# A change to a kernel

A Trainium2 kernel in raw Bass. Each change is traced through the code before it is run; then its result is given, and at the end why.

## The inputs

From the reference program:

~~~python
D_MODEL = 1024
BATCH = 1
SEQ = 512
DEPTH = 1
CTX_LEN = 256
GRID_W = 64
NA_HEADS = 8
HEAD_DIM = 64
NA_WIDTH = NA_HEADS * HEAD_DIM
NA_WIN_ROWS = 8
NA_WIN_COLS = 16
GM_GROUPS = 8
GM_CHUNK = 128
GM_WIDTH = D_MODEL // 2
GM_GROUP_DIM = GM_WIDTH // GM_GROUPS
PEER_HEADS = 8
PEER_N_KEYS = 128
PEER_EXPERTS = PEER_N_KEYS * PEER_N_KEYS
PEER_TOPK = 16
PEER_QDIM = 256
PEER_HALF = PEER_QDIM // 2
PEER_BLOCK = 128
ADA_CHUNKS = 6
EPS = 1e-6
NEG_INF = -1e30
IN_SPLITS = (NA_WIDTH, 2 * NA_WIDTH, 3 * NA_WIDTH, 3 * NA_WIDTH + GM_WIDTH,
             3 * NA_WIDTH + 2 * GM_WIDTH, 3 * NA_WIDTH + 2 * GM_WIDTH + D_MODEL)
IN_COLS = 3 * NA_WIDTH + 2 * GM_WIDTH + 2 * D_MODEL
ATT_HEADS = 8
ATT_KV_HEADS = 2
ATT_HEAD_DIM = 64
ATT_GROUP = ATT_HEADS // ATT_KV_HEADS
WINDOW = 128
ATT_BLOCK = 128
RET_HEADS = 4
RET_KEY_DIM = 128
RET_VAL_DIM = 256
RET_CHUNK = 128
D_FF = -(-8 * D_MODEL // (3 * 256)) * 256
ATT_Q_W = ATT_HEADS * ATT_HEAD_DIM
D_IN = sum(IN_WIDTHS)
def setup_inputs(seed=0):
    out = dict(first_inputs(seed))
    for name, value in second_inputs(seed + 1).items():
        if name != "x":
            out[name + "_2"] = value
    return out
def setup_inputs(seed=0):
    import zlib
    import numpy as np
    out = dict(_drawn_inputs(seed))
    spreads = {}
    factors = {'ctx': 4.958,
     'c_ctx': 3.24,
     'ada_b': 2.836,
     'norm1_g': 8.0,
     'norm2_g': 41.071,
     'na_rpb': 36.061,
     'gm_ln_g': 23.683,
     'gm_bs': 8.0,
     'final_g': 4.511,
     'norm_mix_2': 3.615,
     'att_sinks_2': 64.0,
     'ret_gn_gain_2': 8.0,
     'norm_ffn_2': 12.054,
     'final_norm_2': 8.012}
    for name, (base, spread) in spreads.items():
        noise = np.random.default_rng([zlib.crc32(name.encode()), seed]).standard_normal(out[name].shape)
        drawn = base * np.exp(spread * noise) if base else spread * noise
        out[name] = __import__('jax').numpy.asarray(drawn.astype(out[name].dtype))
    for name, factor in factors.items():
        out[name] = (out[name] * factor).astype(out[name].dtype)
    return out
~~~

## The kernel

This version passes the check below. Parts that the changes do not touch are left out, as marked.

~~~python
from contextlib import ExitStack
import concourse.bass as bass
from concourse import mybir
F32 = mybir.dt.float32
FR = mybir.dt.float32r
U32 = mybir.dt.uint32
ALU = mybir.AluOpType
ACT = mybir.ActivationFunctionType
AX_X = mybir.AxisListType.X
P = 128
D = 1024
KB = D // P
S = 512
TB = S // P
CTX = 256
R = 4
# ... lines 17 to 19 left out
NH = 8
# ... lines 21 to 27 left out
G0 = {}
NT = 0
for _name, _n in PARTS:
    G0[_name] = NT
# ... lines 32 to 34 left out
COLS = {}
_c = 0
for _name, _n in [("n1", 8), ("n2", 8), ("fin1", 8), ("mix2", 8), ("ffn2", 8), ("fin2", 8), ("adab", 48), ("lng", 4),
                  ("gn", 8), ("sink", 8), ("slope", 8)]:
    COLS[_name] = (_c, _c + _n)
    _c += _n
NCOL = _c
# ... lines 42 to 48 stand in the diff
        self.n, self.reg, self.per = start, None, 0
    def add(self, k=1):
        self.n += k
        return self
    def at(self, back=0):
# ... lines 54 to 56 left out
    def leave(self, times):
        assert self.n - self.first == self.per, (self.n - self.first, self.per)
        self.n, self.reg = self.first + self.per * times, None
def chain_loop(eng, tally, times, per, body):
    with eng.Fori(0, times) as i:
# ... lines 62 to 64 left out
def build(nc, A, out):
    with ExitStack() as ctx:
        def sem(name):
            return ctx.enter_context(nc.semaphore(name))
        def allocator(stack):
            return lambda name, shape, dt=F32: stack.enter_context(nc.sbuf_tensor(name, shape, dt))
        sb = allocator(ctx)
        wraw = sb("wraw", [P, R, KB, P])
        whi = sb("whi", [P, R, KB, P], FR)
        wlo = sb("wlo", [P, R, KB, P], FR)
        X = sb("X", [P, KB, S])
        HH = sb("HH", [P, KB, S], FR)
        HL = sb("HL", [P, KB, S], FR)
        T = sb("T", [P, KB, S])
        cols = sb("cols", [P, NCOL])
        mod = sb("mod", [P, 48, 2])
        gsc = sb("gsc", [P, 3, KB])
        ident = sb("ident", [P, P])
# ... lines 83 to 95 stand in the diff
        a2 = allocator(s2)
        QT = a2("QT", [P, 4, S])
        KT = a2("KT", [P, 4, S + CTX])
        VV = a2("VV", [P, 6, S])
# ... lines 100 to 109 stand in the diff
        E = a3("E", [P, 2, 2, WIN])
        PT = a3("PT", [P, 2, 6, P])
        wmask = a3("wmask", [P, HD])
        mx = a3("mx", [P, 3, 3])
        s3.close()
        s2.close()
        SS = T[:, :, :].rearrange("p a b -> p (a b)")[:, 0:2304].rearrange("p (u n) -> p u n", u=3)
        s2 = ExitStack()
        a2 = allocator(s2)
        SG = a2("SG", [P, 16, S])
# ... lines 120 to 129 left out
        a1 = allocator(m1)
# ... lines 131 to 134 left out
        s2 = ExitStack()
# ... lines 136 to 146 left out
        s2 = ExitStack()
# ... lines 148 to 153 left out
        QP = GS[:, 0, :, :].rearrange("p a b -> p (a b)").rearrange("p (n t) -> p n t", t=S)
# ... lines 155 to 159 left out
        a1 = allocator(m1)
# ... lines 161 to 166 left out
        a1 = allocator(m1)
        ATH = a1("ATH", [P, 4, S], FR)
        ATL = a1("ATL", [P, 4, S], FR)
        OT = a1("OT", [P, 8, S])
        s2 = ExitStack()
# ... lines 172 to 177 left out
        AV = a2("AV", [P, 4, P])
        s2.close()
        flat = T[:, :, :].rearrange("p a b -> p (a b)")
        AS = flat[:, 768:1536].rearrange("p (u n) -> p u n", u=3)
# ... lines 182 to 186 left out
        s2 = ExitStack()
# ... lines 188 to 192 left out
        m1.close()
        hid = ExitStack()
        a1 = allocator(hid)
        FH = a1("FH", [P, FB, S], FR)
        FL = a1("FL", [P, FB, S], FR)
        hid.close()
        bank = [ctx.enter_context(nc.psum_tensor(f"bank{b}", [P, S], F32)) for b in range(8)]
        act_dram = nc.dram_tensor("act_dram", (P, P, S), F32).ap()
        gate_dram = nc.dram_tensor("gate_dram", (8, P, P, 64), F32).ap()
        w_in = [sem(f"w_in{s}") for s in range(R)]
        w_hi = sem("w_hi")
        w_lo = sem("w_lo")
# ... lines 205 to 212 stand in the diff
        r_pv = sem("r_pv")
        ctx_in = sem("ctx_in")
        late_in = sem("late_in")
        keys_in = sem("keys_in")
        alibi_in = sem("alibi_in")
        dec_in = sem("dec_in")
        bias_in = [sem(f"bias_in{b}") for b in range(2)]
        silu_c = sem("silu_c")
# ... lines 221 to 228 left out
        gsc_ready = sem("gsc_ready")
# ... lines 230 to 282 left out
        def col(name, k, rows=slice(0, P)):
            a, b = COLS[name]
            return cols[rows, a + k:a + k + 1]
        def bc(ap, axis, n):
            dims = [list(x) for x in ap.ap]
            dims.insert(axis, [0, n])
            return bass.AP(tensor=ap.tensor, offset=ap.offset, ap=dims)
        def evac_before(g):
            return g if g <= G0["V"] else g - COUNT["V"]
# ... lines 292 to 315 stand in the diff
            for g in range(R):
# ... lines 317 to 331 stand in the diff
                    load_w(i * 4 + (G0["pa"] + u), u)
            gu0 = G0["U"] + 4 * TB * U_LEAD
            def store_g(b, buf):
                sp.wait_ge(g_evac, b * 16 + 16)
                sp.dma_start(gate_dram[b, :, :, :].rearrange("i j t -> i (j t)"),
                             GS[:, buf, :, :].rearrange("p j t -> p (j t)")).then_inc(g_out[buf], 16)
            for u in range(8):
                load_w(gu0 + u, u % R)
            for u in range(4):
                load_w(gu0 + 8 + u, u % R)
# ... lines 342 to 358 left out
            def load_ag(j, slot, peeled=False):
                if not peeled:
                    sp.wait_ge(pw_lo, j - R + 1)
                sp.dma_start(AJ[:, slot, :], act_dram[j, :, :]).then_inc(ag_in[slot], 16)
                sp.dma_start(GJ[:, slot, :, :], gate_dram[:, :, j, :].rearrange("b i t -> i b t"))\
                    .then_inc(ag_in[slot], 16)
            for b in range(2):
                sp.wait_ge(g_out[b], 64)
            for u in range(R):
                sp.wait_ge(act_out[u % 2], 16 * (u // 2 + 1))
# ... lines 369 to 371 left out
            for b in range(2):
                sp.wait_ge(act_out[b], 16 * 64)
# ... lines 374 to 381 left out
            for kb in range(KB):
                sp.wait_ge(out_rdy, kb + 1)
                sp.dma_start(out[:, kb, :], T[:, kb, :]).then_inc(out_done, 16)
            sp.wait_ge(out_done, 16 * KB)
        @block.gpsimd
        def _(pool):
# ... lines 388 to 393 left out
            def los(g0, n):
# ... lines 395 to 397 left out
                if n >= 8:
                    with pool.Fori(0, n // 4) as i:
                        for u in range(4):
                            lo(i * 4 + (g0 + u), u)
# ... lines 402 to 413 stand in the diff
                    for r in range(2):
                        L = 15 * 127
                        skewed = bass.AP(tensor=A["rpb"].tensor, offset=(2 * pair + hh) * L + (1 - r) * 127 + 63,
                                         ap=[[8 * L - 1, 64], [127, 14], [1, 64]])
                        pool.dma_start(E[64 * r:64 * r + 64, b, hh, :].rearrange("p (m k) -> p m k", k=64), skewed)\
                            .then_inc(bias_in[b], 16)
                if pair == 0:
                    pool.dma_start(wmask[:, :], A["wmask"]).then_inc(late_in, 16)
            los(15, G0["gates"] - 15)
            pool.wait_ge(at_lo, 32)
            pool.dma_start(wsT[:, :, :], A["wsT"]).then_inc(late_in, 16)
            pool.dma_start(bsb[:, :, :], A["bs"]).then_inc(late_in, 16)
            los(G0["gates"], G0["wq"] - G0["gates"] + 3)
            pool.wait_ge(n_lo, 3 * KB)
            pool.dma_start(keysT, A["keys"]).then_inc(keys_in, 16)
# ... lines 429 to 431 left out
            pool.dma_start(alibi, A["alibi"]).then_inc(alibi_in, 16)
            for h in range(4):
                if h:
                    pool.wait_ge(r_sd, 4 * h)
                pool.dma_start(DEC, A["dec"][h, :, :]).then_inc(dec_in, 16)
            los(G0["rg"] + 3, NT - G0["rg"] - 3)
        @block.scalar
        def _(act):
            def hi(g, slot, turns, peeled=False):
                act.wait_ge(w_in[slot], turns)
                if not peeled:
                    act.wait_ge(tile_done, g - R + 1)
                nc.scalar.activation(whi[:, slot, :, :].rearrange("p k c -> p (k c)"),
                                     wraw[:, slot, :, :].rearrange("p k c -> p (k c)"), ACT.Copy).then_inc(w_hi, 1)
            def ahead(g0, u, i=None):
                t = g0 + u + 3
                if i is None:
                    if t < NT:
                        hi(t, t % R, 16 * (t // R + 1), peeled=t < R)
                else:
                    hi(i * 4 + t, t % R, i * 16 + 16 * (t // R + 1))
# ... lines 453 to 456 left out
            def norm_squares(src, width, ready=None, block_ready=None):
                for kb in range(KB):
# ... lines 459 to 463 left out
                    nc.scalar.activation(T[:, kb, 0:width], src[:, kb, :], ACT.Square).then_inc(n_sq, 1)
            def norm_root(width, b=4):
                norms[0] += 1
                act.wait_ge(n_sum, norms[0])
                nc.scalar.activation(rms[:, 0:width], bank[b][:, 0:width], ACT.Sqrt, bias=eps[:, 0:1], scale=1.0 / D)\
                    .then_inc(n_root, 1)
            def norm_apply(width, gain, shift, H):
                for kb in range(KB):
                    done_blocks[0] += 1
                    act.wait_ge(n_scaled, done_blocks[0])
                    kw = {} if shift is None else {"bias": shift(kb)}
                    nc.scalar.activation(T[:, kb, 0:width], T[:, kb, 0:width], ACT.Identity, scale=gain(kb), **kw)\
# ... lines 476 to 483 stand in the diff
            for g in range(3):
# ... lines 485 to 495 stand in the diff
                    act.wait_ge(at_av, it * 16 + (n - 1))
                b = n % 2
                nc.scalar.activation(PT[:, b, 0:4, :].rearrange("p k q -> p (k q)"), bank[2 * b][:, :], ACT.Copy)\
                    .then_inc(at_pt, 1)
                nc.scalar.activation(PT[:, b, 4:6, :].rearrange("p k q -> p (k q)"), bank[2 * b + 1][:, 0:256],
                                     ACT.Copy).then_inc(at_pt, 1)
            def at1_hi(n, it):
# ... lines 503 to 505 left out
                nc.scalar.activation(YAH[r, bass.ds(it * 2 + pair, 1), a * P:(a + 1) * P]
                                     .rearrange("p o q -> p (o q)"),
                                     bank[2 * (n % 2) + 1][r, 256:384], ACT.Copy).then_inc(at_hi, 1)
            with act.Fori(0, 2) as it:
                for n in range(16 + 3):
                    if n < 16:
                        act.wait_ge(at_masked, it * 16 + (n + 1))
                        nc.scalar.activation(SS[:, n % 3, :], SS[:, n % 3, :], ACT.Exp, bias=mx[:, n % 3, 0:1],
                                             accum_out=mx[:, n % 3, 1:2]).then_inc(at_exp, 1)
# ... lines 515 to 534 left out
                    tile_ready(i * 4 + (G0["gates"] + u))
                    nc.scalar.activation(SG[:, bass.ds(i * 4 + u, 1), :].rearrange("p o t -> p (o t)"),
                                         bank[u][:, :], ACT.Sigmoid).then_inc(tile_evac, 1)
            for b in range(4):
                act.wait_ge(gm_y, b + 1)
                nc.scalar.activation(YBH[:, b, :], MX[:, b, :], ACT.Copy).then_inc(gm_hi, 1)
            for u in range(8):
                ahead(G0["pa"], u)
                if u >= 4:
                    for k in range(2):
                        kb = 2 * (u - 4) + k
                        act.wait_ge(mg_m, kb + 1)
                        nc.scalar.activation(HH[:, kb, :], T[:, kb, :], ACT.Copy).then_inc(mg_hi, 1)
# ... lines 548 to 552 left out
            with act.Fori(0, 4) as i:
                for u in range(4):
                    ahead(G0["wq"], u, i)
                    tile_ready(i * 4 + (G0["wq"] + u))
                    nc.scalar.activation(QP[:, bass.ds(i * 4 + u, 1), :].rearrange("p o t -> p (o t)"),
                                         bank[u][:, :], ACT.Copy).then_inc(tile_evac, 1)
            for n in range(16):
                act.wait_ge(sc_done, n + 1)
                nc.scalar.activation(SC[:, n // 4, 4 * (n % 4):4 * (n % 4) + 4, :].rearrange("p n k -> p (n k)"),
                                     bank[4 + n % 4][:, :], ACT.Copy).then_inc(sc_evac, 1)
# ... lines 563 to 652 left out
            with act.Fori(0, 2) as it:
                for n in range(16 + 3):
                    if n < 16:
                        at2_sink(n, it)
                        nc.scalar.activation(AS[:, n % 3, :], AS[:, n % 3, :], ACT.Exp, bias=amx[:, n % 3, 0:1],
                                             accum_out=amx[:, n % 3, 1:2]).then_inc(at_exp, 1)
# ... lines 659 to 672 left out
            for k in range(8):
                ahead(G0["rg"], k)
                tile_ready(G0["rg"] + k)
                nc.scalar.activation(T[:, k, :], bank[(G0["rg"] + k) % R][:, :], ACT.Silu).then_inc(tile_evac, 1)
                act.wait_ge(rg_mul, k + 1)
                nc.scalar.activation(RH[:, k, :], T[:, k, :], ACT.Copy).then_inc(rg_hi, 1)
# ... lines 679 to 691 left out
            for k in range(8):
# ... lines 693 to 696 left out
                nc.scalar.activation(HH[:, k, :], T[:, k, :], ACT.Copy).then_inc(mg_hi, 1)
# ... lines 698 to 703 left out
            def ffn_body(i, peeled):
                for u in range(4):
# ... lines 706 to 713 left out
                    else:
                        act.wait_ge(ff_mul, i * 2 + (u // 2 + 1))
                        nc.scalar.activation(FH[:, bass.ds(i * 2 + u // 2, 1), :].rearrange("p o t -> p (o t)"),
                                             T[:, u // 2, :], ACT.Copy).then_inc(tile_evac, 1)
# ... lines 718 to 730 left out
        def _(pe):
# ... lines 732 to 738 left out
            def columns(g, slot, e, xh=HH, xl=HL, first=False, split=None):
# ... lines 740 to 743 left out
                for kb in range(KB):
                    if split:
                        pe.wait_ge(split[0], split[1] + kb + 1)
                    mm = three(bank[slot][:, :], whi[:, slot, kb, :], wlo[:, slot, kb, :], xh[:, kb, :], xl[:, kb, :],
                               kb == 0, kb == KB - 1)
                return mm
            def rows(b0, slot, part, xh, xl, blocks):
                wh = whi[:, slot, :, :].rearrange("p k c -> p (k c)")
                wl = wlo[:, slot, :, :].rearrange("p k c -> p (k c)")
                for b in range(blocks):
                    for k in range(2):
                        x = (slice(0, P), 2 * part + k, slice(b * P, (b + 1) * P))
                        w = (slice(0, P), slice(k * S, (k + 1) * S))
                        mm = three(bank[b0 + b][:, :], xh[x], xl[x], wh[w], wl[w], part == 0 and k == 0,
                                   part == 3 and k == 1)
                return mm
            def rows_one(out_, slot, xh, xl, blocks):
                for b in range(blocks):
                    for kb in range(KB):
                        mm = three(out_[:, b * P:(b + 1) * P], xh[:, kb, b * P:(b + 1) * P],
                                   xl[:, kb, b * P:(b + 1) * P], whi[:, slot, kb, :], wlo[:, slot, kb, :],
                                   kb == 0, kb == KB - 1)
                return mm
            blocks = [0]
            def norm_sum(width, b=4):
                for kb in range(KB):
                    blocks[0] += 1
                    pe.wait_ge(n_sq, blocks[0])
# ... lines 772 to 793 stand in the diff
            for u in range(4):
                columns(G0["k"] + u, u, G0["k"] + u)
                for kb in range(KB):
                    mm = three(bank[4 + u][:, 0:CTX], whi[:, u, kb, :], wlo[:, u, kb, :], CH[:, kb, :], CL[:, kb, :],
                               kb == 0, kb == KB - 1)
                mm.then_inc(tile_done, 1)
            pe.wait_ge(tile_evac, G0["v"])
            for u in range(4):
                pe.wait_ge(w_lo, G0["v"] + u + 1)
                rows(0, u, u, HH, HL, TB)
# ... lines 804 to 816 left out
            def at1_turn(n, it):
# ... lines 818 to 822 left out
                for k in range(6):
                    o = bank[2 * b + k // 4][:, (k % 4) * P:(k % 4 + 1) * P]
                    mm = pe.transpose(o, SS[:, n % 3, k * P:(k + 1) * P], ident[:, :])
                mm.then_inc(at_t, 1)
            def at1_values(n, it):
# ... lines 828 to 830 left out
                for k in range(6):
                    mm = pe.matmul(bank[2 * b + 1][64 * hh:64 * hh + 64, 256:384],
                                   VV[:, k, (4 * it + 2 * pair + hh) * HD:(4 * it + 2 * pair + hh + 1) * HD], PT[:, b, k, :], start=(k == 0), stop=(k == 5))
                mm.then_inc(at_av, 1)
# ... lines 835 to 844 left out
                columns(G0["gu"] + u, u, G0["gu"] + u).then_inc(tile_done, 1)
            for u in range(4):
                pe.wait_ge(w_lo, G0["gv"] + u + 1)
                rows(4, u, u, HH, HL, TB).then_inc(tile_done, 1)
            with pe.Fori(0, 4) as i:
# ... lines 850 to 862 stand in the diff
                                   GV[:, tb, 64 * g:64 * g + 64], wsT[:, g, :], start=True, stop=True)
            mm.then_inc(gm_mix, 1)
            def narrow(g, slot, e, xh, xl):
                tile_wait(g, e)
                for half in range(2):
                    for kb in range(4):
                        k = 4 * half + kb
                        mm = three(bank[slot + 4 * half][:, :], whi[:, slot, k, :], wlo[:, slot, k, :], xh[:, kb, :],
                                   xl[:, kb, :], kb == 0, kb == 3)
                mm.then_inc(tile_done, 1)
# ... lines 873 to 893 left out
            for n in range(16):
# ... lines 895 to 897 left out
                for k in range(4):
                    hp = 4 * quad + k
                    mm = pe.matmul(bank[4 + quad][:, k * P:(k + 1) * P], QP[:, hp, tb * P:(tb + 1) * P],
                                   keysT[:, hp, :], start=True, stop=True)
                mm.then_inc(sc_done, 1)
            def u_tile(g, slot):
                columns(g, slot, g).then_inc(tile_done, 1)
            for tb in range(TB):
# ... lines 906 to 913 left out
                for k in range(3):
                    mm = pe.transpose(bank[4][:, k * P:(k + 1) * P], sel3[:, k, :], ident[:, :])
                mm.then_inc(tk_tr, 1)
            pe.wait_ge(tk_it, TB)
            def gate_group(q, n, half, peeled=False):
# ... lines 919 to 922 left out
                for e in range(4):
                    s = 4 * half + e
                    pe.matmul(b[:, e * P:(e + 1) * P], A1[:, s, :], B1[:, s, :], start=True, stop=False)
                    mm = pe.matmul(b[:, e * P:(e + 1) * P], A2[:, s, :], B1[:, s, :], start=False, stop=True)
                mm.then_inc(g_done, 1)
# ... lines 928 to 940 left out
            def add_up(slot, xh, xl, first, last):
                for kb in range(KB):
                    mm = three(bank[kb][:, :], whi[:, slot, kb, :], wlo[:, slot, kb, :], xh, xl, first, last)
                mm.then_inc(tile_done, 1)
# ... lines 945 to 965 left out
            for h in range(2):
                if h:
                    pe.wait_ge(tile_evac, evac_before(G0["rv"]))
                for u in range(4):
                    pe.wait_ge(w_lo, G0["rv"] + 4 * h + u + 1)
                    rows(4 - 4 * h, u, u, HH, HL, TB).then_inc(tile_done, 1)
            tile_wait(G0["av"], G0["rv"] + 4 - e0 + 3)
            rows_one(bank[4], 0, HH, HL, TB).then_inc(tile_done, 1)
            columns(G0["ak"], 1, G0["ak"] - e0).then_inc(tile_done, 1)
            pe.wait_ge(tile_evac, evac_before(G0["rg"]))
            def at2_scores(n, it):
# ... lines 977 to 980 left out
                rr = slice(64 * r, 64 * r + 64)
# ... lines 982 to 984 left out
            def at2_turn(n, it):
# ... lines 986 to 989 left out
                for k in range(2):
                    mm = pe.transpose(bank[2 * b][:, k * P:(k + 1) * P], AS[:, n % 3, k * P:(k + 1) * P], ident[:, :])
                mm.then_inc(at_t, 1)
            def at2_values(n, it):
# ... lines 994 to 998 left out
                for k in range(2):
                    kb = max(a - 1 + k, 0)
                    mm = pe.matmul(bank[2 * b + 1][64 * r:64 * r + 64, 256:384], AV[:, kb, 64 * r:64 * r + 64],
                                   APT[:, b, k, :], start=(k == 0), stop=(k == 1))
                mm.then_inc(at_av, 1)
# ... lines 1004 to 1012 left out
            for h in range(4):
                for J in range(TB + 1):
# ... lines 1015 to 1020 left out
                    if J:
                        K = J - 1
# ... lines 1023 to 1025 left out
                        for vb in range(2):
                            mm = pe.matmul(bank[2 * (h % 2) + vb][:, K * P:S],
# ... lines 1028 to 1030 left out
                        mm.then_inc(r_pv, 1)
            for h in range(4):
                pe.wait_ge(r_oc, h + 1)
                for vb in range(2):
                    mm = pe.matmul(bank[4 + h][:, :], ones[:, :], OT[:, 2 * h + vb, :], start=(vb == 0), stop=(vb == 1))
                mm.then_inc(gn_mu, 1)
            for h in range(4):
                pe.wait_ge(gn_sq, 2 * h + 2)
                for vb in range(2):
                    mm = pe.matmul(bank[4 + h][:, :], ones[:, :], T[:, 2 * h + vb, :], start=(vb == 0), stop=(vb == 1))
                mm.then_inc(gn_var, 1)
# ... lines 1042 to 1073 left out
        def _(v):
            chain = Tally()
            def then(ins):
                ins.then_inc(dve, 1)
                chain.add()
                v.wait_ge(dve, chain.at())
            scaled = [0, 0, 0]
            def norm_rstd(width):
                scaled[0] += 1
                v.wait_ge(n_root, scaled[0])
                then(nc.vector.reciprocal(rstd[:, 0:width], rms[:, 0:width]))
            def norm_scale(src, width):
                for kb in range(KB):
                    nc.vector.tensor_tensor(T[:, kb, 0:width], src[:, kb, :], rstd[:, 0:width], ALU.mult)\
                        .then_inc(n_scaled, 1)
            def norm_low(width, H, L):
                for kb in range(KB):
                    scaled[2] += 1
# ... lines 1092 to 1126 stand in the diff
            v.wait_ge(tile_done, G0["gu"])
            for b in range(6):
                ins = nc.vector.tensor_copy(VV[:, b, :], bank[b][:, :])
                if b >= 2:
                    ins.then_inc(tile_evac, 1)
            v.wait_ge(late_in, 16)
            def at1_mask(n, it):
                pair, hh, a = n // 8, n // 4 % 2, n % 4
                b = n % 2
                if n % 8 == 0:
                    v.wait_ge(bias_in[pair], it * 64 + 64)
                    for k in range(2):
                        e3 = E[:, pair, k, :].rearrange("p (m k) -> p m k", k=HD)
                        ins = nc.vector.tensor_tensor(e3, e3, bc(wmask[:, :], 1, 14), ALU.add)
# ... lines 1141 to 1149 left out
            def at1_prob(n, it):
                c = n % 3
                v.wait_ge(at_exp, it * 16 + (n + 1))
                then(nc.vector.reciprocal(mx[:, c, 2:3], mx[:, c, 1:2]))
                nc.vector.tensor_scalar(SS[:, c, :], SS[:, c, :], mx[:, c, 2:3], None, ALU.mult).then_inc(at_p, 1)
            def at1_low(n, it):
                pair, hh, a = n // 8, n // 4 % 2, n % 4
                v.wait_ge(at_hi, it * 16 + (n + 1))
                r = slice(64 * hh, 64 * hh + 64)
                dst = YAL[r, bass.ds(it * 2 + pair, 1), a * P:(a + 1) * P].rearrange("p o q -> p (o q)")
                h = YAH[r, bass.ds(it * 2 + pair, 1), a * P:(a + 1) * P].rearrange("p o q -> p (o q)").bitcast(F32)
                nc.vector.tensor_tensor(dst, bank[2 * (n % 2) + 1][r, 256:384], h, ALU.subtract).then_inc(at_lo, 1)
# ... lines 1162 to 1167 stand in the diff
            then(ins)
            for tb in range(TB):
                ins = nc.vector.bn_aggr(st[:, 2 * tb + 16:2 * tb + 18], bn[:, tb, :])
            then(ins)
            for tb in range(TB):
                nc.vector.tensor_copy(st[:, 4 + tb:5 + tb], st[:, 2 * tb + 17:2 * tb + 18]).then_inc(gm_var, 1)
            v.wait_ge(gm_root, 1)
            then(nc.vector.reciprocal(st[:, 12:16], st[:, 8:12]))
# ... lines 1176 to 1184 stand in the diff
            for b in range(4):
                then(nc.vector.scalar_tensor_tensor(
                    MX[:, b, :].rearrange("p (c q) -> p c q", c=TB), bank[4 + b][:, :].rearrange("p (c q) -> p c q", c=TB),
                    col("lng", b), bc(bsb[:, b, :], 1, TB), ALU.mult, ALU.add))
                nc.vector.tensor_tensor(MX[:, b, :], MX[:, b, :], UT[:, b, :], ALU.mult).then_inc(gm_y, 1)
# ... lines 1190 to 1193 left out
            v.wait_ge(tile_evac, G0["pa"])
            v.wait_ge(gm_lo, 4)
            for u in range(4):
                v.wait_ge(tile_done, G0["pa"] + u + 1)
# ... lines 1198 to 1204 left out
            for u in range(4):
                v.wait_ge(tile_done, G0["pb"] + u + 1)
                nc.vector.tensor_tensor(SG[:, 8 + 2 * u, :], bank[u][:, :], SG[:, 8 + 2 * u, :], ALU.mult)
                ins = nc.vector.tensor_tensor(SG[:, 9 + 2 * u, :], bank[4 + u][:, :], SG[:, 9 + 2 * u, :], ALU.mult)
                ins.then_inc(tile_evac, 1)
                v.wait_ge(tile_evac, G0["pb"] + u + 1)
                for k in (2 * u, 2 * u + 1):
                    nc.vector.tensor_tensor(T[:, k, :], T[:, k, :], SG[:, 8 + k, :], ALU.add).then_inc(mg_m, 1)
# ... lines 1213 to 1222 left out
            for k in range(8):
                v.wait_ge(tile_done, G0["out"] + k + 1)
                residual(bank[k % R][:, :], k, mod[:, 16 + k, 0:1]).then_inc(tile_evac, 1)
# ... lines 1226 to 1228 left out
            def topk(tb):
                v.wait_ge(sc_evac, tb * 4 + 4)
                then(nc.vector.tensor_copy(SSc, SC[:, tb, :, :]))
                def sixteen(lists, values, indices, count):
                    for n in range(count):
                        ins = nc.vector.max(values(n)[:, 0:8], lists(n))
                    then(ins)
                    for n in range(count):
                        ins = nc.vector.max_index(indices(n)[:, 0:8], values(n)[:, 0:8], lists(n))
                    then(ins)
                    for n in range(count):
                        ins = nc.vector.match_replace(lists(n), values(n)[:, 0:8], lists(n), MASKED)
                    then(ins)
                    for n in range(count):
                        ins = nc.vector.max(values(n)[:, 8:16], lists(n))
                    then(ins)
                    for n in range(count):
                        ins = nc.vector.max_index(indices(n)[:, 8:16], values(n)[:, 8:16], lists(n))
# ... lines 1247 to 1261 left out
                for w in range(2):
                    then(nc.vector.tensor_tensor(cand, bc(babf[:, w, :, :], 3, 16), iota16, ALU.is_equal))
                    then(nc.vector.tensor_tensor(cand, cand, bc(idx[:, w], 2, 16), ALU.mult))
                    ins = nc.vector.tensor_reduce(sel3[:, w, :].rearrange("p (h k) -> p h k", h=NH), cand, AX_X,
# ... lines 1266 to 1270 left out
                nc.vector.tensor_tensor(sel3[:, 2, :].rearrange("p (h k) -> p h k", h=NH), bv[:, :, :],
                                        bc(hs[:, 1, :], 2, 16), ALU.mult).then_inc(tk_sel, 1)
# ... lines 1273 to 1284 left out
            def onehots(q, half, peeled=False):
# ... lines 1286 to 1293 left out
                nc.vector.tensor_tensor(B1[:, 4 * half:4 * half + 4, :], bc(iota[:, :], 1, 4),
                                        bc(IT[:, 1, bass.ds(q * 4, 4)], 2, P), ALU.is_equal).then_inc(oh_ready, 1)
# ... lines 1296 to 1395 left out
            for k in range(8):
# ... lines 1397 to 1399 left out
                nc.vector.tensor_tensor(T[:, k, :], T[:, k, :], OT[:, k, :], ALU.mult).then_inc(rg_mul, 1)
# ... lines 1401 to 1411 left out
            for k in range(8):
# ... lines 1413 to 1415 left out
                nc.vector.tensor_tensor(OT[:, k, :], bank[g % R][:, :], OT[:, k, :], ALU.mult).then_inc(tile_evac, 1)
                v.wait_ge(tile_evac, evac_before(g) + 1)
                nc.vector.tensor_tensor(T[:, k, :], T[:, k, :], OT[:, k, :], ALU.add).then_inc(mg_m, 1)
# ... lines 1419 to 1481 left out
    return np.concatenate([parts[name] for name, _ in PARTS])
def feature_rows(x):
    return x.reshape(x.shape[0], -1, P).transpose(2, 1, 0)
def pack(inp):
# ... lines 1486 to 1491 left out
    tables = dict(n1=col(inp["norm1_g"][0]), n2=col(inp["norm2_g"][0]), fin1=col(inp["final_g"]),
                  mix2=col(inp["norm_mix_2"][0]), ffn2=col(inp["norm_ffn_2"][0]), fin2=col(inp["final_norm_2"]),
                  adab=col(inp["ada_b"][0]), lng=col(inp["gm_ln_g"][0]), gn=col(inp["ret_gn_gain_2"][0]),
                  sink=np.broadcast_to(sinks, (P, 8)), slope=np.broadcast_to(slopes, (P, 8)))
    rpb = np.zeros((8, 15, 127), f)
    rpb[:, :, 48:79] = inp["na_rpb"][0]
    qc, kc = np.arange(HD)[:, None], np.arange(HD)[None, :]
    start = np.clip(qc - 8, 0, HD - 16)
    window = np.where((kc >= start) & (kc < start + 16), 0.0, NEG).astype(f)
    i, j = np.arange(P)[:, None], np.arange(2 * P)[None, :]
    dist = i + P - j
    alibi = np.where((dist >= 0) & (dist < P), -dist, NEG).astype(f)
    ahead = np.arange(S)[None, :] - np.arange(P)[:, None]
    dec = np.stack([np.where(ahead >= 0, (1.0 - 2.0 ** (-5 - h)) ** np.maximum(ahead, 0), 0.0) for h in range(4)])
# ... lines 1506 to 1514 stand in the diff
        bs=bs.reshape(4, P, P).transpose(1, 0, 2), keys=inp["peer_keys"][0].reshape(16, P, P).transpose(2, 0, 1))
def kernel(**inputs):
    import numpy as np
    import concourse.bacc as bacc
# ... lines 1519 to 1521 left out
    for name, a in pack({k: np.asarray(v) for k, v in inputs.items()}).items():
        a = np.ascontiguousarray(a)
# ... lines 1524 to 1529 left out
~~~

## The check

Each version is built for the chip and then run in the instruction-level simulator with its race detector on. The run must end, and the outputs must be finite and agree with the reference within bounds. A version can fail by a data race, a semaphore race, a deadlock, NaN or inf, wrong values, a read of memory that it has not written, or a refusal by the build. The simulator fills memory that was never written with NaN and refuses most reads of bytes that still belong to an earlier tile.

## Change 1, to the kernel above

~~~diff
--- before.py
+++ after.py
@@ -42,7 +42,7 @@
 U_LEAD = 3
 U_GATE = 16
 U_TAIL = 32 - TB * U_LEAD - U_GATE
-CONST0 = 64
+CONST0 = 48
 MASKED = -3e38
 class Tally:
     def __init__(self, start=0):
@@ -83,13 +83,17 @@
         ones = sb("ones", [P, P])
         iota = sb("iota", [P, P])
         eps = sb("eps", [P, 1])
-        rms = sb("rms", [P, S])
-        rstd = sb("rstd", [P, S])
+        rr = sb("rr", [P, 2, S])
+        rms, rstd = rr[:, 0, :], rr[:, 1, :]
+        sc_row = rr[:, :, :].rearrange("p a b -> p (a b)")
         st = sb("st", [P, 24])
         bn = sb("bn", [P, TB, 6])
         m1 = ExitStack()
         a1 = allocator(m1)
-        adaw = a1("adaw", [P, R, KB, P])
+        s2 = ExitStack()
+        ada1 = allocator(s2)("ada1", [P, 16, D])
+        s2.close()
+        adaw = a1("adaw", [P, R, D])
         YAH = a1("YAH", [P, 4, S], FR)
         YAL = a1("YAL", [P, 4, S], FR)
         s2 = ExitStack()
@@ -100,10 +104,13 @@
         s3 = ExitStack()
         a3 = allocator(s3)
         CX = a3("CX", [P, KB, CTX])
+        s4 = ExitStack()
+        a4 = allocator(s4)
+        sc2 = a4("sc2", [P, 2, D])
+        junk = a4("junk", [P, 2, D])
+        s4.close()
         CH = a3("CH", [P, KB, CTX], FR)
         CL = a3("CL", [P, KB, CTX], FR)
-        cc = a3("cc", [P, KB, 2])
-        scc = a3("scc", [P, KB, 2])
         s3.close()
         s3 = ExitStack()
         a3 = allocator(s3)
@@ -205,8 +212,12 @@
         tile_done = sem("tile_done")
         tile_evac = sem("tile_evac")
         ada_in = [sem(f"ada_in{s}") for s in range(R)]
+        ada1_in = [sem(f"ada1_in{a}") for a in range(16)]
         ada_used = sem("ada_used")
-        ada_evac = sem("ada_evac")
+        ada_mul = sem("ada_mul")
+        ada_ctx = sem("ada_ctx")
+        c_in = sem("c_in")
+        c2_in = sem("c2_in")
         const_in = sem("const_in")
         const2_in = sem("const2_in")
         n_eps = sem("n_eps")
@@ -292,24 +303,19 @@
         block = ctx.enter_context(nc.Block())
         @block.sync
         def _(sp):
-            NCONST = 0
-            for dst, src in ((X[:, :, :], A["x"]), (cols[:, :], A["cols"]), (ones[:, :], A["ones"]),
-                             (cc[:, :, :], A["c"])):
+            sp.dma_start(sc2[:, :, :], bass.AP(tensor=A["c"].tensor, offset=0, ap=[[0, P], [D, 2], [1, D]])).then_inc(c_in, 16)
+            for dst, src in ((X[:, :, :], A["x"]), (cols[:, :], A["cols"]), (ones[:, :], A["ones"])):
                 sp.dma_start(dst, src).then_inc(const_in, 16)
-                NCONST += 16
-            assert NCONST == CONST0
-            def load_ada(a, slot, peeled=False):
-                if not peeled:
-                    sp.wait_ge(ada_used, a - R + 1)
-                sp.dma_start(adaw[:, slot, :, :].rearrange("p k c -> p (k c)"), A["ada"][a, :, :])\
-                    .then_inc(ada_in[slot], 16)
+            for a in range(16):
+                sp.dma_start(ada1[:, a, :], A["ada"][a, :, :]).then_inc(ada1_in[a], 16)
+            def load_ada(a, slot):
+                sp.wait_ge(ada_used, a - R + 1)
+                sp.dma_start(adaw[:, slot, :], A["ada"][a, :, :]).then_inc(ada_in[slot], 16)
             def load_w(g, slot, peeled=False):
                 if not peeled:
                     sp.wait_ge(w_lo, g - R + 1)
                 sp.dma_start(wraw[:, slot, :, :].rearrange("p k c -> p (k c)"), A["w"][g, :, :])\
                     .then_inc(w_in[slot], 16)
-            for a in range(R):
-                load_ada(a, a, peeled=True)
             sp.dma_start(CX[:, :, :], A["ctx"]).then_inc(ctx_in, 16)
             for dst, src in ((ident[:, :], A["ident"]), (iota[:, :], A["iota"])):
                 sp.dma_start(dst, src).then_inc(const2_in, 16)
@@ -317,15 +323,23 @@
                 load_w(g, g, peeled=True)
             with sp.Fori(0, 3) as i:
                 for u in range(4):
-                    load_ada(i * 4 + (4 + u), u)
-            with sp.Fori(0, 4) as i:
-                for u in range(4):
                     load_w(i * 4 + (4 + u), u)
-            with sp.Fori(0, 4) as i:
-                for u in range(4):
-                    load_w(i * 4 + (G0["gates"] + u), u)
+            for a in range(16, 20):
+                load_ada(a, a % R)
+            for g in range(16, 20):
+                load_w(g, g % R)
+            load_ada(20, 0)
+            load_ada(21, 1)
+            with sp.Fori(0, 3) as i:
+                for u in range(4):
+                    load_w(i * 4 + (20 + u), u)
                     for k in range(2):
-                        load_ada(i * 8 + (16 + 2 * u + k), (2 * u + k) % R)
+                        load_ada(i * 8 + (22 + 2 * u + k), (22 + 2 * u + k) % R)
+            load_w(32, 0)
+            load_ada(46, 2)
+            load_ada(47, 3)
+            for g in range(33, G0["pa"]):
+                load_w(g, g % R)
             n = (G0["U"] - G0["pa"]) // 4 + TB * U_LEAD
             with sp.Fori(0, n) as i:
                 for u in range(4):
@@ -402,12 +416,18 @@
                     g0, n = g0 + n // 4 * 4, n % 4
                 for u in range(n):
                     lo(g0 + u, (g0 + u) % R)
+            pool.wait_ge(silu_c, 1)
+            for a in range(KB):
+                pool.wait_ge(ada_used, a + 1)
+                nc.gpsimd.tensor_tensor(ada1[:, a, :], ada1[:, a, :], sc2[:, 1, :], ALU.mult).then_inc(ada_mul, 1)
             los(0, 15)
             for pair in range(4):
                 b = pair % 2
                 if pair == 0:
                     pool.wait_ge(tile_evac, G0["gu"])
                     pool.wait_ge(n_lo, 2 * KB)
+                    pool.dma_start(sc_row, bass.AP(tensor=A["c"].tensor, offset=0, ap=[[0, P], [1, D]]))\
+                        .then_inc(c2_in, 16)
                 if pair >= 2:
                     pool.wait_ge(at_masked, 8 * (pair - 1))
                 for hh in range(2):
@@ -476,8 +496,9 @@
                         .then_inc(n_aff, 1)
                     act.wait_ge(n_aff, done_blocks[0])
                     nc.scalar.activation(H[:, kb, :], T[:, kb, 0:width], ACT.Copy).then_inc(n_hi, 1)
+            act.wait_ge(c_in, 16)
+            nc.scalar.activation(sc2[:, :, :], sc2[:, :, :], ACT.Silu).then_inc(silu_c, 1)
             act.wait_ge(const_in, CONST0)
-            nc.scalar.activation(scc[:, :, :], cc[:, :, :], ACT.Silu).then_inc(silu_c, 1)
             norm_squares(X, S)
             act.wait_ge(n_eps, 1)
             norm_root(S)
@@ -485,11 +506,21 @@
                 ahead(-3, g)
             act.wait_ge(gsc_ready, 1)
             norm_apply(S, lambda kb: gsc[:, 0, kb:kb + 1], lambda kb: mod[:, kb, 0:1], HH)
+            ahead(0, 0)
             norm_squares(CX, CTX, ready=[(n_lo, KB), (ctx_in, 16)])
+            ahead(1, 0)
+            for a in range(KB):
+                act.wait_ge(ada_mul, a + 1)
+                nc.scalar.activation(ada1[:, a, :], ada1[:, a, :], ACT.Copy, accum_out=mod[:, a, 1:2])\
+                    .then_inc(ada_ctx, 1)
             norm_root(CTX)
+            ahead(2, 0)
+            act.wait_ge(gsc_ready, 2)
             norm_apply(CTX, lambda kb: gsc[:, 1, kb:kb + 1], lambda kb: mod[:, kb, 1:2], CH)
-            for g in range(12):
+            for g in range(3, 12):
                 ahead(g, 0)
+            act.wait_ge(c2_in, 16)
+            nc.scalar.activation(sc_row, sc_row, ACT.Silu).then_inc(silu_c, 1)
             def at1_evac(n, it):
                 act.wait_ge(at_t, it * 16 + (n + 1))
                 if n >= 2:
@@ -772,22 +803,10 @@
                     mm = pe.matmul(bank[b][:, 0:width], ones[:, :], T[:, kb, 0:width], start=(kb == 0),
                                    stop=(kb == KB - 1))
                 mm.then_inc(n_sum, 1)
-            def ada_tile(a, slot, turns, k):
-                pe.wait_ge(ada_in[slot], turns)
-                for kb in range(KB):
-                    mm = pe.matmul(bank[7][:, 2 * k:2 * k + 2], adaw[:, slot, kb, :], scc[:, kb, :], start=(kb == 0),
-                                   stop=(kb == KB - 1))
-                mm.then_inc(ada_used, 1)
             pe.wait_ge(const_in, CONST0)
             norm_sum(S)
-            pe.wait_ge(silu_c, 1)
-            for unit in range(2):
-                if unit:
-                    pe.wait_ge(ada_evac, unit)
-                for k in range(8):
-                    ada_tile(8 * unit + k, k % R, 16 * (2 * unit + k // R + 1), k)
-            for u in range(4):
-                if u == 3:
+            for u in range(4):
+                if u == 2:
                     norm_sum(CTX)
                 columns(G0["q"] + u, u, 0, first=True, split=(n_lo, 0) if u == 0 else None).then_inc(tile_done, 1)
             pe.wait_ge(n_lo, 2 * KB)
@@ -850,13 +869,8 @@
                 for u in range(4):
                     g = i * 4 + (G0["gates"] + u)
                     columns(g, u, g).then_inc(tile_done, 1)
-                    if u == 0:
-                        pe.wait_ge(ada_evac, i + 2)
-                    for k in (2 * u, 2 * u + 1):
-                        ada_tile(0, k % R, i * 32 + 16 * (4 + k // R + 1), k)
             pe.wait_ge(gm_vn, 4)
             pe.wait_ge(late_in, 48)
-            pe.wait_ge(ada_evac, 6)
             for g in range(NH):
                 for tb in range(TB):
                     mm = pe.matmul(bank[4 + g // 2][64 * (g % 2):64 * (g % 2) + 64, tb * P:(tb + 1) * P],
@@ -1092,35 +1106,47 @@
                     v.wait_ge(n_hi, scaled[2])
                     nc.vector.tensor_tensor(L[:, kb, :], T[:, kb, 0:width], H[:, kb, :].bitcast(F32), ALU.subtract)\
                         .then_inc(n_lo, 1)
-            def ada_rows(unit):
-                v.wait_ge(ada_used, unit * 8 + 8)
-                a = COLS["adab"][0]
-                nc.vector.tensor_tensor(mod[:, bass.ds(unit * 8, 8), :],
-                                        bank[7][:, 0:16].rearrange("p (n c) -> p n c", c=2),
-                                        bc(cols[:, bass.ds(unit * 8 + a, 8)], 2, 2), ALU.add).then_inc(ada_evac, 1)
+            def row_sum(tile, sc, products, a, who):
+                return nc.vector.tensor_tensor_reduce(products, tile, sc, 1.0, 0.0, ALU.mult, ALU.add,
+                                                       mod[:, a, who:who + 1])
+            def add_bias(a0, n, who):
+                m = mod[:, a0:a0 + n, who]
+                a = COLS["adab"][0] + a0
+                then(nc.vector.tensor_tensor(m, m, cols[:, a:a + n], ALU.add))
             def gain_scale(k, chunk, who, name):
                 a, b = COLS[name]
                 nc.vector.scalar_tensor_tensor(gsc[:, k, :], mod[:, chunk:chunk + 8, who], 1.0, cols[:, a:b], ALU.add,
                                                ALU.mult).then_inc(gsc_ready, 1)
             nc.vector.memset(eps[:, :], EPS).then_inc(n_eps, 1)
-            v.wait_ge(const_in, CONST0)
-            for unit in range(2):
-                ada_rows(unit)
-            v.wait_ge(ada_evac, 2)
+            v.wait_ge(silu_c, 1)
+            for a in range(16):
+                if a == 11:
+                    norm_rstd(S)
+                    norm_scale(X, S)
+                v.wait_ge(ada1_in[a], 16)
+                if a >= 2:
+                    v.wait_ge(ada_used, a - 1)
+                row_sum(ada1[:, a, :], sc2[:, 0, :], junk[:, a % 2, :], a, 0).then_inc(ada_used, 1)
+            v.wait_ge(ada_used, 16)
+            add_bias(0, 16, 0)
             gain_scale(0, 8, 0, "n1")
+            norm_low(S, HH, HL)
+            for a in range(KB, 16):
+                ins = row_sum(ada1[:, a, :], sc2[:, 1, :], ada1[:, a, :], a, 1)
+            then(ins)
+            v.wait_ge(ada_ctx, KB)
+            add_bias(0, 16, 1)
             gain_scale(1, 8, 1, "n1")
-            norm_rstd(S)
-            norm_scale(X, S)
-            norm_low(S, HH, HL)
             def copy_tile(g, dst, src):
                 v.wait_ge(tile_done, g + 1)
                 return nc.vector.tensor_copy(dst, src)
-            for u in range(3):
+            for u in range(2):
                 copy_tile(u, QT[:, u, :], bank[u][:, :]).then_inc(tile_evac, 1)
             norm_rstd(CTX)
             norm_scale(CX, CTX)
             norm_low(CTX, CH, CL)
-            copy_tile(3, QT[:, 3, :], bank[3][:, :]).then_inc(tile_evac, 1)
+            for u in range(2, 4):
+                copy_tile(u, QT[:, u, :], bank[u][:, :]).then_inc(tile_evac, 1)
             for u in range(4):
                 copy_tile(G0["k"] + u, KT[:, u, 0:S], bank[u][:, :])
                 nc.vector.tensor_copy(KT[:, u, S:S + CTX], bank[4 + u][:, 0:CTX]).then_inc(tile_evac, 1)
@@ -1162,6 +1188,12 @@
             chain_loop(v, chain, 2, 2 + 16 * 2, lambda it: [
                 (at1_mask(n, it) if n < 16 else None, at1_prob(n - 1, it) if 1 <= n <= 16 else None,
                  at1_low(n - 3, it) if n >= 3 else None) for n in range(16 + 3)])
+            v.wait_ge(silu_c, 2)
+            def ada_rows(a0, a1):
+                for a in range(a0, a1):
+                    v.wait_ge(ada_in[a % R], 16 * (a // R - 3))
+                    row_sum(adaw[:, a % R, :], sc_row, adaw[:, a % R, :], a, 0).then_inc(ada_used, 1)
+            ada_rows(16, 32)
             v.wait_ge(tile_evac, G0["gates"])
             for tb in range(TB):
                 ins = nc.vector.bn_stats(bn[:, tb, :], GV[:, tb, :])
@@ -1176,9 +1208,9 @@
             for tb in range(TB):
                 nc.vector.tensor_scalar(GV[:, tb, :], GV[:, tb, :], st[:, 2 * tb + 16:2 * tb + 17],
                                         st[:, 12 + tb:13 + tb], ALU.subtract, ALU.mult).then_inc(gm_vn, 1)
-            with v.Fori(2, 6) as i:
-                ada_rows(i)
-            v.wait_ge(ada_evac, 6)
+            ada_rows(32, 48)
+            v.wait_ge(ada_used, 48)
+            add_bias(16, 32, 0)
             gain_scale(2, 32, 0, "n2")
             v.wait_ge(gm_mix, 1)
             v.wait_ge(late_in, 48)
@@ -1506,9 +1538,9 @@
     bs = np.repeat(inp["gm_bs"][0].reshape(4, 2, 1, P), HD, axis=2)
     return dict(
         w=pack_tiles(inp),
-        ada=inp["ada_w"][0].reshape(KB, P, 48, P).transpose(2, 1, 0, 3).reshape(48, P, D),
+        ada=inp["ada_w"][0].T.reshape(48, P, D),
         x=feature_rows(inp["x"][0]), ctx=feature_rows(inp["ctx"][0]),
-        c=np.stack([inp["c"][0].reshape(KB, P), inp["c_ctx"].reshape(KB, P)], -1).transpose(1, 0, 2),
+        c=np.stack([inp["c"][0], inp["c_ctx"].reshape(D)]),
         cols=np.concatenate([tables[n] for n in COLS], 1), ones=np.ones((P, P), f), ident=np.eye(P, dtype=f),
         iota=np.broadcast_to(np.arange(P, dtype=f), (P, P)), wmask=np.concatenate([window, window]), alibi=alibi,
         dec=dec.astype(f), rpb=np.broadcast_to(rpb, (HD, 8, 15, 127)), wsT=inp["gm_ws"][0].transpose(2, 0, 1),
~~~

### Trace

1. Hunks in order.
- `CONST0` 64 to 48.
- `rms`, `rstd` become halves of `rr`; `sc_row` spans both. `ada1` [P,16,D] is opened and closed in `m1`, so it aliases `adaw`, `YAH`, `YAL`, `QT`, `KT` and part of `VV`.
- `sc2`, `junk` alias `CH`, `CL`; `cc`, `scc` go.
- New semaphores `ada1_in[0..15]`, `ada_mul`, `ada_ctx`, `c_in`, `c2_in`; `ada_evac` goes.
- SP: broadcast load of `sc2`, 16 loads of `ada1`, new interleave of `load_w` and `load_ada`.
- Pool: multiplies `ada1[:, 0:8]` in place; loads `sc_row`.
- ACT: Silu on `sc2`, accumulation into `mod[:, a, 1:2]`, wait on `gsc_ready` 2, Silu on `sc_row`.
- PE: ada matmuls and their waits go; `norm_sum(CTX)` moves to u == 2.
- DVE: `row_sum`, `add_bias`; `v.wait_ge(const_in, CONST0)` goes; `ada_rows` rewritten.
- Host: new layouts of `ada` and `c`.

2. Constants and layout. Three DMAs remain on `const_in`, 3 × 16 = 48, equal to `CONST0`. `ada_w[0].T.reshape(48, P, D)` puts output column 128a + p in row p of block a, which is `mod[p, a]`. The `c` pattern `[[0, P], [D, 2], [1, D]]` gives row 0 = c, row 1 = c_ctx. These agree.

3. Removed DVE wait on `const_in`. Does DVE read `X` or `cols` early? `norm_rstd(S)` at a == 11 waits for `n_root` 1, which ACT raises after `act.wait_ge(const_in, CONST0)`. `norm_scale(X, S)` and `add_bias` follow it. Closed through ACT.

4. First row-sum loop. `junk` alternates on a % 2; at a = 2 the wait is `ada_used` ≥ 1, at a = 15 it is ≥ 14, so trip a − 2 has finished with the slot. `v.wait_ge(ada_used, 16)` precedes `add_bias(0, 16, 0)`, whose `then` orders it before `gain_scale`. Pool overwrites `ada1[:, a]` only after `ada_used` ≥ a + 1, and ACT reads it after `ada_mul` ≥ a + 1. Every operand is SBUF, legal for Pool. `tensor_tensor_reduce` is new to the kernel; the Trainium skill does not say whether this call form is accepted.

5. Aliases early on, per partition: `ada1` block a covers 4a to 4a + 4 KiB. `adaw` is 0–16, `YAH` 16–24, `YAL` 24–32, `QT` 32–40, `KT` 40–52, `VV` 52–64, `CX` starts at 64, clear of `ada1`. `QT` (blocks 8, 9) is first written by `copy_tile(0)`, after the second row sums with `then(ins)` and after `v.wait_ge(ada_ctx, KB)`. `CH` (over `sc2`) is written after `act.wait_ge(gsc_ready, 2)`, which follows all DVE and Pool reads of `sc2`. `CL` (over `junk`) follows `n_hi`. All three close. `ada1` is dead outside the first phase and ends within the extent that `m1` already had, so the space peak does not grow.

6. `load_ada(16..19)` writes `adaw` slots 0..3, the bytes of `ada1` blocks 0..3. Its own wait is `ada_used` ≥ 13..16, which covers only DVE's first reads, not Pool's in-place writes or ACT's accumulation. Is there another order? SP first passes `load_w(4..15)`; `load_w(15)` waits `w_lo` ≥ 12. Pool's `lo(11)` follows `hi(11)`, issued by `ahead(8, 0)`, after `act.wait_ge(gsc_ready, 2)`. `gsc_ready` 2 follows `v.wait_ge(ada_ctx, KB)`. The link from `lo` to `w_hi` sits in left-out lines; `wlo` is formed against `whi`, and with that link the suspicion closes.

7. SP interleave. Weights: 4..15, 16..19, 20..31, 32, 33 up to `G0["pa"]`; ada: 16..19, 20, 21, 22..45, 46, 47. None is missing. In the loop slot u holds g = 20 + 4i + u, and slot (22 + 2u + k) % 4 matches a % 4. DVE waits `16 * (a // R - 3)`: a = 16 gives 16, a = 33 gives 80, a = 47 gives 128, one load per turn, with `ada_used` ≥ a − 3 freeing the slot. Deadlock? `load_ada(20)` needs `ada_used` 17, which DVE gives after the attention loop; `gu` tiles 12..15 and `gv` 16..19 are loaded before it. `load_ada(36)` needs `ada_used` 33, after `v.wait_ge(tile_evac, G0["gates"])` = 20, which needs only tiles below 20. `load_w(32)` needs `w_lo` 29, independent of DVE. No cycle appears in printed lines.

8. ACT and PE reorder. PE: columns 0, 1, then `norm_sum(CTX)`, needing `n_sq` 16; ACT squares `CX` after `n_lo` 8. `ahead(0, 0)` is `hi(3)`, peeled. `ahead(1, 0)` is `hi(4)`, waiting `tile_done` 1; `ahead(2, 0)` waits `tile_done` 2. Both come before `norm_sum(CTX)` on PE. DVE copies tiles 0, 1 and then waits `n_root` 2. The chain advances.

9. `sc_row` load. It overwrites `rms` and `rstd`. Pool waits `n_lo` ≥ 16, which follows `n_hi`, `n_scaled` and so the last reads of `rstd` and `rms` in the context norm. ACT waits `c2_in` 16, DVE waits `silu_c` 2. `silu_c` has two increments, both from ACT, the second behind `c2_in`, itself behind Pool's wait on the first. The next norm writes `rms` after `n_sum` 3, far past `ada_used` 48 through the merge. No conflict here. `act.wait_ge(c2_in, 16)` needs `tile_evac` ≥ `G0["gu"]` = 12, from tiles whose `hi` calls (up to 14) precede it.

10. Removed PE waits on `ada_evac`. They guarded `bank[7]` against ada results, which no longer exist. Did `pe.wait_ge(ada_evac, 6)` also guard the mixing matmuls? They write banks 4..7, read earlier by the evacuation of `gv` into `GV`; `pe.wait_ge(gm_vn, 4)` follows `v.wait_ge(tile_evac, G0["gates"])`. It covers them. In the `k` phase `bank[4]` is written after `pe.wait_ge(n_lo, 2 * KB)`, past `norm_root(CTX)`.

11. `ada_rows(16, 32)` and `(32, 48)` write `adaw` in place and `mod[:, a, 0]`; the next DMA into the slot waits for that instruction's increment. `mod[:, 16:48, 1]` is no longer written. The printed readers include `mod[:, kb, 1:2]`, `mod[:, 8:16, 1]` and `mod[:, 16 + k, 0:1]`; the other residual calls are left out. `YAH` lies over blocks 4, 5 and is written in attention, long after `ada_ctx` 8. `norm_scale(X, S)` now writes `T` earlier, still after `n_root` 1, which follows PE's reads of `T`.

12. ACT's accumulator into `mod[:, a, 1:2]` and DVE's writes to `mod[:, 8:16, 1]` touch different elements; `add_bias(0, 16, 1)` waits for both.

13. Weighing. No fault follows from the printed lines. The riskiest new access is the DMA of `load_ada(16)` over `ada1` block 0, closed only indirectly by `sp.wait_ge(w_lo, g - R + 1)` at g = 15 together with `act.wait_ge(gsc_ready, 2)`. Residual risk lies in the new reduce instruction at build and in about 19 extra semaphores. The forecast is a pass.

Verdict before the run: it passes the check (chance of passing: 66 in 100).

### Result

The version passed the check.

## Why change 1 passed

A near version failed with a data race:

~~~text
RaceCondition: Single-core race (core 0)
WRITE(junk) without proper synchronization with prior op WRITE(junk) which is DVE instruction #2, but this WRITE is only synchronized with DVE instructions through #0.
Prior Instruction I-9984 : DVE TENSOR_TENSOR_REDUCE wait:S[ada1_in0]>=16 out=[dt.float32@junk_set:[[1024, 128], [1, 1024]], dt.float32@mod_set:[[96, 128], [1, 1]]] in=[dt.float32@ada1_set:[[16384, 128], [1, 1024]], dt.float32@sc2_set:[[2048, 128], [1, 1024]], 0, 1] isa_opcode=174 verify=True op_name=TENSOR_TENSOR_REDUCE rd1_en=True subdim=0 shape=CustomDveShape.TTSS imm2=0.0 row=1 perf_max=0 stateful=False 
[cut]
~~~

From that version to this one:

~~~diff
--- before.py
+++ after.py
@@ -108,5 +108,5 @@
         a4 = allocator(s4)
         sc2 = a4("sc2", [P, 2, D])
-        junk = a4("junk", [P, D])
+        junk = a4("junk", [P, 2, D])
         s4.close()
         CH = a3("CH", [P, KB, CTX], FR)
@@ -218,4 +218,5 @@
         ada_ctx = sem("ada_ctx")
         c_in = sem("c_in")
+        c2_in = sem("c2_in")
         const_in = sem("const_in")
         const2_in = sem("const2_in")
@@ -427,5 +428,5 @@
                     pool.wait_ge(n_lo, 2 * KB)
                     pool.dma_start(sc_row, bass.AP(tensor=A["c"].tensor, offset=0, ap=[[0, P], [1, D]]))\
-                        .then_inc(c_in, 16)
+                        .then_inc(c2_in, 16)
                 if pair >= 2:
                     pool.wait_ge(at_masked, 8 * (pair - 1))
@@ -519,5 +520,5 @@
             for g in range(3, 12):
                 ahead(g, 0)
-            act.wait_ge(c_in, 32)
+            act.wait_ge(c2_in, 16)
             nc.scalar.activation(sc_row, sc_row, ACT.Silu).then_inc(silu_c, 1)
             def at1_evac(n, it):
@@ -1124,5 +1125,7 @@
                     norm_scale(X, S)
                 v.wait_ge(ada1_in[a], 16)
-                row_sum(ada1[:, a, :], sc2[:, 0, :], junk[:, :], a, 0).then_inc(ada_used, 1)
+                if a >= 2:
+                    v.wait_ge(ada_used, a - 1)
+                row_sum(ada1[:, a, :], sc2[:, 0, :], junk[:, a % 2, :], a, 0).then_inc(ada_used, 1)
             v.wait_ge(ada_used, 16)
             add_bias(0, 16, 0)
~~~

The most fragile place is the first row-sum loop on VectorE, where every `row_sum` also writes its products into `junk`. Trip a writes `junk[:, a % 2, :]` and, from a = 2, first passes `v.wait_ge(ada_used, a - 1)`. Until `ada_rows`, only this loop increments `ada_used`, one per trip. A count of a − 1 therefore means trips 0 to a − 2 have finished, the last writer of that slot among them: a = 2 waits for 1, a = 15 for 14.

The near version had a single `junk` of shape [P, D] and called `row_sum(..., junk[:, :], a, 0)` with only the wait on `ada1_in[a]`. Its message names two writes of `junk` on DVE. The prior one is I-9984, trip 0 by `wait:S[ada1_in0]>=16`, instruction #2. The later one, likely trip 1, is synchronized only through #0.

The rule comes from the message: two writes of the same bytes on VectorE need a wait or an explicit drain between them, even where nothing reads them. The Trainium skill, under VectorE: DVE Perf Modes, warns of a same-engine read after a write and does not speak of a write after a write. Whether the near version would suffer on a chip is not run.

The trace in hindsight. Two statements are false, and neither changes the verdict. Step 1 says `ada1` aliases part of `VV`, but `ada1` spans 64 KiB per partition and `VV` lies at 52–64, as step 5 counts, so all of `VV` is aliased. Step 7 calls `w_lo` 29 independent of DVE, but SP loads weight tile 28 only behind `load_ada(37)`, which waits for `ada_used` 34 from DVE. Step 4 decided it: it ran the alternation of `junk` at a = 2 and a = 15, the lines that remove the reported race; the two versions also differ in `c2_in`, which the message does not name. Step 13 ranked `load_ada(16)` over `ada1` as riskier, while the near version failed at `junk`. Step 6 rested on the left-out wait inside `lo`. Steps 7 and 9 took `G0["gu"]` = 12 and `G0["gates"]` = 20 by inference, since `PARTS` is left out. Step 11 left some residual calls unseen. The result settles that the build accepts `tensor_tensor_reduce` in this form and the added semaphores, and that the simulator finds the alias of step 6 ordered and no unwritten part of `mod` read.

To carry over. When a change adds a loop of VectorE instructions that dump an unread output into a scratch buffer, check that before each rewrite of a scratch slot there is a wait that covers that slot's previous writer, or an explicit drain. The race detector does not accept program order on the engine for two writes.
